# A change to a kernel

A Trainium2 kernel in raw Bass. Each change is traced through the code before it is run; then its result is given, and at the end why.

## The inputs

From the reference program:

~~~python
D_MODEL = 1024
BATCH = 1
SEQ = 512
DEPTH = 1
NSA_HEADS = 8
NSA_KV_GROUPS = 2
NSA_HEAD_DIM = 64
CMP_LEN = 32
CMP_STRIDE = 16
CMP_HIDDEN = 128
SLC_LEN = 64
N_SELECT = 16
WINDOW = 512
Q_BLOCK = 128
FORCE_SCORE = 1e4
HGRN_HEADS = 4
HGRN_KEY_DIM = 128
HGRN_VAL_DIM = 128
HGRN_CHUNK = 64
D_FF = -(-8 * D_MODEL // (3 * 256)) * 256
RMS_EPS = 1e-6
NSA_WIDTH = NSA_HEADS * NSA_HEAD_DIM
NSA_KV_WIDTH = NSA_KV_GROUPS * NSA_HEAD_DIM
HGRN_KEY_WIDTH = HGRN_HEADS * HGRN_KEY_DIM
HGRN_VAL_WIDTH = HGRN_HEADS * HGRN_VAL_DIM
MIX_WIDTH = NSA_WIDTH + HGRN_VAL_WIDTH
IN_SIZES = (NSA_WIDTH,) + (NSA_KV_WIDTH,) * 6 + (3 * NSA_HEADS, HGRN_KEY_WIDTH, HGRN_KEY_WIDTH, HGRN_VAL_WIDTH, HGRN_VAL_WIDTH)
IN_WIDTH = sum(IN_SIZES)
DEPTH_2 = 2
HEAD_DIM = 64
ROPE_THETA = 10000.0
BLOCK = 128
NORM_EPS = 1e-6
NEG_INF = -1e30
DA_HEADS = D_MODEL // (2 * HEAD_DIM)
DA_QK = DA_HEADS * 2 * HEAD_DIM
DA_V = DA_HEADS * 2 * HEAD_DIM
WINDOW_2 = 128
SW_HEADS = D_MODEL // HEAD_DIM
def setup_inputs(seed=0):
    out = dict(first_inputs(seed))
    for name, value in second_inputs(seed + 1).items():
        if name != "x":
            out[name + "_2"] = value
    return out
def setup_inputs(seed=0):
    import zlib
    import numpy as np
    out = dict(_drawn_inputs(seed))
    spreads = {}
    factors = {'norm_mix': 2.956,
     'q_norm': 8.0,
     'k_norm': 8.0,
     'hgrn_o_norm': 5.601,
     'norm_ffn': 3.302,
     'attn_norm_2': 3.063,
     'ffn_norm_2': 3.749,
     'da_q_norm_2': 6.359,
     'da_k_norm_2': 6.313,
     'da_subln_2': 4.28,
     'kv_norm_2': 8.0,
     'k_norm_2': 8.0,
     'sw_q_norm_2': 8.0,
     'sw_sinks_2': 195.788}
    for name, (base, spread) in spreads.items():
        noise = np.random.default_rng([zlib.crc32(name.encode()), seed]).standard_normal(out[name].shape)
        drawn = base * np.exp(spread * noise) if base else spread * noise
        out[name] = jnp.asarray(drawn.astype(out[name].dtype))
    for name, factor in factors.items():
        out[name] = (out[name] * factor).astype(out[name].dtype)
    return out
~~~

## The kernel

This version passes the check below. Parts that the changes do not touch are left out, as marked.

~~~python
from contextlib import ExitStack
import numpy as np
import concourse.bass as bass
from concourse import mybir
F = mybir.dt.float32
R = mybir.dt.float32r
BF = mybir.dt.bfloat16
I32 = mybir.dt.int32
U8 = mybir.dt.uint8
ALU = mybir.AluOpType
ACT = mybir.ActivationFunctionType
AX = mybir.AxisListType
# ... lines 13 to 30 stand in the diff
        self.name, self.u0, self.n, self.x, self.ready, self.banks = name, u0, n, x, ready, banks
        self.kt, self.k0, self.m0, self.ncols, self.per = kt, k0, m0, ncols, per
# ... lines 33 to 72 left out
def plan(ST, n_units):
    P, work, waiting, split = [], [], [], set()
    held = {"dense": 0, "ar": 0}
    done = set()
    def put(*s):
        P.append(s)
        done.add(s)
        if s[0] == "lo" and s[2] == 1:
            split.add(s[1])
# ... lines 82 to 84 left out
    def later(n, fn):
        waiting.append([n, fn])
# ... lines 87 to 98 left out
    def drive(a, b, ratio, gate=lambda: True):
        acc, left = 0.0, True
        while step(a):
            acc += ratio
            while acc >= 1:
                acc -= 1
                if left and gate():
                    left = step(b)
                else:
                    tick()
    def need_unit(u):
        while u not in split:
            put(*work.pop(0))
    def fm(st, evac, lead=1, operand=None):
        st, m = ST[st], 0
        while m < st.n:
# ... lines 115 to 120 left out
            for k in range(st.kt):
                for q in range(g):
                    if operand:
                        operand(k)
# ... lines 125 to 130 stand in the diff
                    yield
            m += g
    def tm(st, evac):
        st = ST[st]
        for ul in range(8 // st.per):
            u = st.u0 + ul
            need_unit(u)
# ... lines 138 to 143 stand in the diff
                tick()
# ... lines 145 to 150 left out
    def qk_norm(st, m, rope):
        put("qsq", st, m)
# ... lines 153 to 160 stand in the diff
            later(10, lambda: put("lazy", lazy))
    def pipeline(name, n):
        for t in range(n + 4):
            for kind, lag in ORDER:
# ... lines 165 to 176 stand in the diff
                        def finish(hd=hd):
                            put("hst", "d", hd)
                            put("om", "do", hd)
                        later(2, finish)
                    if kind == "vl" and name == "s" and s % 8 == 7:
                        put("omc", "so", s // 8)
# ... lines 183 to 189 stand in the diff
                flush()
# ... lines 191 to 227 left out
    prj = fm("in", evac_in, lead=3)
# ... lines 229 to 238 left out
        for kv in range(2):
# ... lines 240 to 265 left out
    att = first_mixer()
    prj = tm("hv", lambda i: put("e_hv", i))
# ... lines 268 to 276 left out
    prj = fm("h3", lambda m: now("e_h", m))
# ... lines 278 to 325 left out
    prj = second_mixer()
# ... lines 327 to 332 left out
    def ffn(f, nxt, lazy):
        for part, n in enumerate(PARTS):
# ... lines 335 to 338 left out
            drain(fm(f"{f}d{part}", lambda m, st=f"{f}d{part}", last=last: residual(st, m, nxt if last else None, lazy),
# ... lines 340 to 342 left out
    drain(tm("dv0", lambda i: put("e_dv", i)))
    drain(tm("dv1", lambda i: put("e_dv", 4 + i)))
    def evac_qk(m):
        cur[0] = m + 1
        qk_norm("qk", m, True)
    state["att"] = pipeline("d", 32)
    state["first_over"] = False
# ... lines 350 to 356 stand in the diff
    put("ns")
    for m in range(8):
        later(14 + 3 * m, lambda m=m: put("xq", m))
    def evac_sq(m):
        cur[0] = m + 1
        qk_norm("sq", m, True)
    drain(fm("ks", lambda m: qk_norm("ks", m, True), lead=2))
    drain(tm("vs", lambda i: put("e_vs", i)))
    flush()
    over[0], cur[0] = 0, 0
# ... lines 367 to 375 left out
class Engine:
    def __init__(self, e, chain):
        self.e, self.chain, self.n, self.had = e, chain, 0, {}
    def wait_ge(self, sem, value):
        if value > self.had.get(id(sem), 0):
            self.e.wait_ge(sem, value)
            self.had[id(sem)] = value
    def then(self, ins):
        self.n += 1
        ins.then_inc(self.chain, 1)
    def settle(self):
        self.wait_ge(self.chain, self.n)
NAMES = (
# ... lines 389 to 400 stand in the diff
    def sbt(name, cols, dt=F):
        return ctx.enter_context(nc.sbuf_tensor(name, [128, cols], dt))
    with ctx:
        XT = sbt("XT", 8 * T)
        hx_only = ExitStack()
        HH = hx_only.enter_context(nc.sbuf_tensor("HH", [128, 8 * T], R))
# ... lines 407 to 415 stand in the diff
        GP = sbt("GP", G_N)
        RC = sbt("RC", T)
        RSN = sbt("RSN", T)
# ... lines 419 to 431 stand in the diff
        bank = [ctx.enter_context(nc.psum_tensor(f"bank{i}", [128, 512], F))[:, :] for i in range(8)]
        S = {name: ctx.enter_context(nc.semaphore("s_" + name)) for name in NAMES}
        def cut(t, n, w=T):
            return [t[:, k * w:(k + 1) * w] for k in range(n)]
# ... lines 436 to 454 stand in the diff
            return P1[:, a * T:a * T + n]
# ... lines 456 to 460 left out
        w1 = [p1(16, 4 * T), p1(20, 4 * T)]
        xc = [p1(32, T), p1(33, T)]
# ... lines 463 to 465 left out
        W2, KC, KCT = P1[:, 37 * T:37 * T + 128], P1[:, 37 * T + 128:37 * T + 192], P1[:, 37 * T + 192:37 * T + 320]
        HG = P1[:, 38 * T:38 * T + 256]
        GT = P1[:, 38 * T + 256:38 * T + 352]
        ra, rk, ri = pb[0:3]
        e2 = [pb[3]] + [CF[:, C_RM:C_RM + T]] * 5
# ... lines 471 to 484 stand in the diff
        gq8 = [LBT[:, 32:33], LBT[:, 33:34], LBT[:, 34:35]]
        scb = [bank[4], bank[5], bank[2]]
        ptb, ob, nb = bank[6], bank[7], bank[3]
        ST, n_units = stages()
        PLAN = plan(ST, n_units)
        units = []
# ... lines 491 to 505 left out
        OP = {f"h{v}": 8 * v for v in range(10)}
        FF = {"f1": 0, "f2": 68, "f3": 136}
        FA = {"f1": 0, "f2": 22, "f3": 44}
        NM = {"in": -2, "qk": 6, "ks": 22, "sq": 24}
        SC = {"n": 0, "d": 64, "s": 128}
# ... lines 511 to 513 left out
        OUT = {n: n + "_o" for n in ("in", "vg", "hv", "h3", "wo", "qk", "do", "ks", "vs", "sq", "so")}
# ... lines 515 to 536 left out
        def out_of(st):
            if st[0] == "f":
                return "ff_o", FF[st[0:2]]
            return OUT[st], 0
        def unit_of(st, m):
# ... lines 542 to 555 stand in the diff
            load_x(0)
            load_x(1)
            load(0)
            load(1)
            for m in range(2, 8):
                load_x(m)
            e.dma_start(CF[:, :], D["c_f"]).then_inc(S["cf"], 16)
# ... lines 563 to 574 stand in the diff
            p.wait_ge(S["outs"], 8 * 16)
        @block.tensor
        def _(e):
            p = Engine(e, None)
            nb_free, ar_free, ar_n = [None], [("h3_o", 11), ("h3_o", 12)], [0]
            def norm_bank(sem, value):
                if nb_free[0]:
                    p.wait_ge(S[nb_free[0][0]], nb_free[0][1])
                nb_free[0] = (sem, value)
            def ar_bank(sem, value):
# ... lines 585 to 587 left out
                ar_free[k] = (sem, value)
                return bank[k]
# ... lines 590 to 596 stand in the diff
                    b = bank[st.banks[i]][:, 0:st.ncols]
                    if k == 0 and name in ("hv", "dv1") and i == 3:
                        norm_bank(*(("hv_o", 4) if name == "hv" else ("dv_o", 8)))
                    elif k == 0 and PRE.get((name, i)):
                        p.wait_ge(S[PRE[name, i][0]], PRE[name, i][1])
                    p.wait_ge(S["op"], OP[st.ready] + k + 1)
                    c, tok = kk * st.ncols, slice(i * 128, (i + 1) * 128)
                    x_h, x_l = hi[st.x][k][:, tok], lo[st.x][k][:, tok]
                    w_h, w_l = w_h[:, c:c + st.ncols], w_l[:, c:c + st.ncols]
# ... lines 606 to 629 left out
                w_h, w_l = w_h[:, k * 128:(k + 1) * 128], w_l[:, k * 128:(k + 1) * 128]
# ... lines 631 to 635 left out
            def lazy(j):
                p.wait_ge(S["cf"], 16)
                p.wait_ge(S["st_acc"], 8 * (j + 1))
                norm_bank("lz_e2", j + 1)
                e.matmul(nb, ones, ACC[:, :], start=True, stop=True).then_inc(S["lz_a"], 1)
# ... lines 641 to 645 left out
            def qst(st, m):
                g = NM[st] + m
# ... lines 648 to 658 stand in the diff
                if kv == 0:
                    p.wait_ge(S["vg_o"], 1)
                else:
                    p.wait_ge(S["c_ge"], 4)
# ... lines 663 to 665 left out
                if q == 3:
                    done.then_inc(S["c_hid"], 1)
            def c_k1(g):
# ... lines 669 to 676 left out
            def c_k2(g):
# ... lines 678 to 691 left out
            def c_sc(i):
# ... lines 693 to 699 left out
                for h in range(8):
                    rows = slice(64 * (h % 2), 64 * (h % 2) + 64)
# ... lines 702 to 705 left out
            def c_tp(i):
# ... lines 707 to 710 left out
                    p.wait_ge(S["c_pt"], i)
# ... lines 712 to 718 stand in the diff
                elif s < 64:
                    first = (("c_m", 8), ("c_m", 8), ("hv_o", 3))[s]
                    p.wait_ge(S[first[0]], first[1])
                elif s < 128:
                    p.wait_ge(S["dv_o"], {4: 1, 5: 2, 2: 7}[(4, 5, 2)[s % 3]])
                else:
                    p.wait_ge(S["vs_o"], 2)
# ... lines 726 to 731 stand in the diff
                if a == "n":
                    h, b, i = nsa(n)
                    rows = slice(64 * (h % 2), 64 * (h % 2) + 64)
                    p.wait_ge(S["in_o"], 4 + h // 2 + 1)
                    p.wait_ge(S["kt"], 4 * (b + 1))
                    scores(n, qtt[h // 2][rows, i * 128:(i + 1) * 128], ktt[b][h // 4][rows, 0:(i + 1) * 128],
# ... lines 738 to 756 stand in the diff
                if g == 0:
                    p.wait_ge(S["c_pt"], 4)
                elif a != "n" and n == 0:
                    p.wait_ge(S["dv_o" if a == "d" else "vs_o"], 3)
                p.wait_ge(S["tc"], g)
                if a == "n":
                    src, blocks = p_n[n % 4], range(n % 4 + 1)
                elif a == "d":
                    src, blocks = p_d[2 * n % 6], range(n % 4 + 1)
                else:
                    src, blocks = p_s[n % 4], (0, 1) if n % 4 else (1,)
# ... lines 768 to 846 left out
            def ob0(h):
# ... lines 848 to 851 left out
                e.matmul(nb[:, 0:128], HV[:, h * 128:(h + 1) * 128], at[:, 0:128], start=True, stop=False,
                         skip_group_check=True)
            def ov(h, n):
                at, s = hx[4 * (h % 2) + 3], hx[12 + (3 * h + n - 1) % 2]
# ... lines 856 to 860 left out
                done.then_inc(S["hg_ov"], 1)
            def hst(a, h):
# ... lines 863 to 866 left out
                else:
# ... lines 868 to 874 stand in the diff
                if name in steps:
                    steps[name](*at)
        @block.scalar
        def _(e):
            p = Engine(e, S["a_chain"])
            sq_free = [None]
            def square_slot(sem, value):
                if sq_free[0]:
                    p.wait_ge(S[sq_free[0][0]], sq_free[0][1])
                sq_free[0] = (sem, value)
            def table(name):
# ... lines 886 to 895 stand in the diff
                    p.wait_ge(S["st_acc"], m - 3)
                e.activation(tmp[m % 4], xt[m], ACT.Square).then_inc(S["st_sq"], 1)
            def res(st, m, nxt):
                if not nxt:
                    return
                sem, base = out_of(st)
                g = {"h2": 8, "h3": 16, "h5": 24, "h6": 32, "h9": 40}[nxt] + m
                p.wait_ge(S[sem], base + ST[st].m0 + m + 1)
                p.wait_ge(S["st_acc"], g)
                e.activation(sqb[0], xt[m], ACT.Square).then_inc(S["st_sq"], 1)
            def lazy(j):
# ... lines 907 to 910 left out
                e.activation(RST[:, :], s, ACT.Exp, scale=-0.5).then_inc(S["lz_rst"], 1)
                p.wait_ge(S["lz_pe"], j + 1)
                e.activation(c, nb[:, 0:8:2], ACT.Ln, bias=eps, scale=1.0 / 1024).then_inc(S["lz_ln"], 1)
                p.wait_ge(S["lz_ln"], j + 1)
# ... lines 915 to 921 stand in the diff
                table("natural_log_exp_and_others")
            def qsq(st, m):
                g = NM[st] + m
                p.wait_ge(S["unit"], unit_of(st, m))
                square_slot("nm_st", g + 1)
                b = ST[st].banks[m % len(ST[st].banks)]
                e.activation(sqb[1], bank[b], ACT.Square).then_inc(S["nm_sq"], 1)
            def qst(st, m):
                g = NM[st] + m
                r = tmp[m % 2]
                p.wait_ge(S["nm_nr"], g + 1)
                p.then(e.activation(r, r, ACT.Ln))
                p.settle()
                e.activation(r, r, ACT.Exp, scale=-0.5).then_inc(S["nm_rs"], 1)
                if st == "in" and m < 4:
                    p.wait_ge(S["in_o"], m + 1)
                    for k in range(4):
# ... lines 939 to 953 stand in the diff
                e.activation(g, g, ACT.Exp, scale=-1.0).then_inc(S["gt_a"], 1)
            def c_ge(kv):
                p.wait_ge(S["c_hid"], kv + 1)
                p.wait_ge(S["zeros"], 4)
                if kv:
                    p.wait_ge(S["c_kmm"], 2)
                for r in range(4):
                    e.activation(HG.rearrange("p (g r n) -> p g r n", g=2, r=4)[:, :, r, 0:31],
                                 bank[4][:, 0:62].rearrange("p (g n) -> p g n", g=2),
                                 ACT.Gelu_apprx_tanh).then_inc(S["c_ge"], 1)
                if kv == 0:
                    table("natural_log_exp_and_others")
            def c_k1(g):
# ... lines 967 to 1019 left out
            def tn(a, n):
# ... lines 1021 to 1025 left out
                e.activation(pts[g % 2][:, 0:w], ptb[:, 0:w], ACT.Copy).then_inc(S["tc"], 1)
            def vl(a, n):
                if a == "n" and n % 16 == 15:
                    p.wait_ge(S["vl"], n + 1)
# ... lines 1030 to 1036 stand in the diff
            def om(st, k):
                if st == "do":
                    p.wait_ge(S["hn"], HN["d"] + k + 1)
# ... lines 1040 to 1046 stand in the diff
                operand_hi("h1", "a", k, OM[:, k * T:(k + 1) * T] if k < 4 else h3[k])
            def bounds():
# ... lines 1049 to 1053 left out
            def e_h(m):
                src = tmp[m % 4] if m >= 4 else h3[m]
# ... lines 1056 to 1101 left out
            def e_gu(f, part, m):
# ... lines 1103 to 1108 left out
                else:
                    x_ = ST[f"{f}d{part}"].x
                    p.wait_ge(S["ff_y"], g + 1)
# ... lines 1112 to 1118 stand in the diff
            for name, *at in PLAN:
                if name in steps:
                    steps[name](*at)
        @block.vector
        def _(e):
            p = Engine(e, S["v_chain"])
# ... lines 1125 to 1131 stand in the diff
                p.wait_ge(S["gp"], 16)
                p.wait_ge(S["unit"], FREE.get(v, 0))
                p.then(e.tensor_scalar(h, xt[m], g, None, ALU.mult))
                p.settle()
                e.scalar_tensor_tensor(lo[x_][m], xt[m], g, h.bitcast(F), ALU.mult, ALU.subtract).then_inc(S["op"], 1)
# ... lines 1137 to 1145 left out
                    e.tensor_scalar(LBT[:, 32 + k:33 + k], GP[:, c:c + 1], f, None, ALU.mult).then_inc(S["gain"], 1)
            def res(st, m, nxt):
                b = bank[ST[st].banks[(ST[st].m0 + m) % len(ST[st].banks)]]
                sem, base = out_of(st)
# ... lines 1150 to 1185 left out
                e.tensor_scalar(ra, ra, -pi, pi, ALU.max, ALU.min).then_inc(S["rope_v"], 1)
# ... lines 1187 to 1190 left out
            def qst(st, m):
# ... lines 1192 to 1198 left out
                e.scalar_tensor_tensor(r, nb, 1.0 / 64, e2[0 if st == "in" else 1], ALU.mult,
                                       ALU.add).then_inc(S["nm_nr"], 1)
                p.wait_ge(S["nm_rs"], g + 1)
                p.wait_ge(S["gain"], 5)
                if st == "in":
                    gc, dst = (GP[:, G_KS + m - 2:G_KS + m - 1], tmp[2 + m % 2]) if m < 4 else (gq8[0], qtt[m - 4])
                elif st == "qk":
                    gc, dst = GP[:, G_DK:G_DK + 1] if m % 2 else gq8[1], tmp[2 + m % 2]
# ... lines 1207 to 1228 stand in the diff
                else:
                    p.wait_ge(S["unit"], ST[st].u0 + 8 // ST[st].per)
                p.wait_ge(S["lz_c"], n)
                return bank[ST[st].banks[i]], LBT[:, 24 + i:25 + i]
            def e_vg(i):
                b, r_ = token_rows("vg", i, 1)
                g = GT[:, i * 24:(i + 1) * 24]
                p.wait_ge(S["zeros"], 4)
# ... lines 1237 to 1243 left out
            def e_hv(i):
                b, r_ = token_rows("hv", i, 1)
                p.wait_ge(S["c_hid"], 2)
                e.tensor_scalar(HV[:, i * T:(i + 1) * T], b, r_, None, ALU.mult).then_inc(S["hv_o"], 1)
            def e_dv(j):
                b, r_ = token_rows("dv0" if j < 4 else "dv1", j % 4, 3)
                c = j % 4 * 1024 + j // 4 * 512
# ... lines 1251 to 1257 stand in the diff
                src = xc[kv][64 * g:64 * g + 64, :].rearrange("p (n l) -> p l n", l=16)
                p.wait_ge(S["in_o"], kv + 1)
                p.wait_ge(S["c_hid"], kv)
# ... lines 1261 to 1265 left out
            def c_k1(g):
# ... lines 1267 to 1354 left out
            def operand_lo(v, x_, k, src):
                p.wait_ge(S["oph"], {"h1": 0, "h4": 8, "h8": 16}[v] + k + 1)
                e.tensor_tensor(lo[x_][k], src, hi[x_][k].bitcast(F), ALU.subtract).then_inc(S["op"], 1)
            def om(st, k):
# ... lines 1359 to 1365 stand in the diff
                l0, l1 = GP[:, G_LB:G_LB + 4], GP[:, G_LB + 4:G_LB + 8]
                p.then(e.tensor_tensor(LBT[:, 0:4], l0, l1, ALU.max))
                p.settle()
                e.tensor_tensor(LBT[:, 4:8], l0, LBT[:, 0:4], ALU.subtract)
                e.tensor_tensor(LBT[:, 8:12], l1, LBT[:, 0:4], ALU.subtract).then_inc(S["lb_v"], 1)
# ... lines 1371 to 1469 left out
                    e.tensor_tensor(dst, dst, h3[h + 8], ALU.mult).then_inc(S["hg_mix"], 1)
            def e_gu(f, part, m):
# ... lines 1472 to 1474 left out
                p.wait_ge(S["unit"], unit_of(f"{f}g{part}", m))
# ... lines 1476 to 1479 left out
                else:
                    x_ = ST[f"{f}d{part}"].x
                    p.wait_ge(S["ff_up"], g + 1)
                    e.tensor_tensor(s, b, s, ALU.mult).then_inc(S["ff_o"], 1)
# ... lines 1484 to 1490 stand in the diff
            for name, *at in PLAN:
                if name in steps:
                    steps[name](*at)
        @block.gpsimd
        def _(e):
            p = Engine(e, S["g_chain"])
            def accumulate(g):
                src = tmp[g % 4] if g < 8 else sqb[0]
# ... lines 1499 to 1510 left out
            def consts():
                p.wait_ge(S["cii"], 16)
                e.tensor_copy(CI[:, :], p1(8, 1024)).then_inc(S["ci"], 1)
                p.wait_ge(S["ci"], 1)
                e.memset(VP, 0.0).then_inc(S["zeros"], 1)
                e.memset(VC, 0.0).then_inc(S["zeros"], 1)
                e.memset(KC, 0.0).then_inc(S["zeros"], 1)
                e.memset(HG, 0.0).then_inc(S["zeros"], 1)
            def qst(st, m):
                if st == "in":
# ... lines 1521 to 1542 stand in the diff
                v, b3, q3 = [a.rearrange("p (n c) -> p n c", c=2 * m) for a in (hx[8 + d % 3], bc, q)]
# ... lines 1544 to 1546 left out
                if m < 64:
                    e.tensor_tensor(v[:, :, m:2 * m], b3[:, :, m:2 * m], edge, ALU.subtract).then_inc(S["hg_sp"], 1)
# ... lines 1549 to 1565 left out
            steps = {"x": x, "res": res, "consts": consts, "qst": qst, "zero": zero, "dec": dec, "wh0": wh0,
# ... lines 1567 to 1570 left out
def constants():
    p = np.arange(128)
    cf = np.zeros((128, C_N), np.float32)
# ... lines 1574 to 1584 stand in the diff
        cf[:, C_MC + 32 * i:C_MC + 32 * i + 32] = np.where(end[None, :] <= t[:, None], 0.0, -1e30)
        cf[:, C_MC + 32 * i + 31] = -1e30
        cf[:, C_VA + i] = t >= 31
# ... lines 1588 to 1592 left out
    cb = np.zeros((128, 640), np.float32)
# ... lines 1594 to 1599 left out
    ci = np.zeros((128, 8 * 128), np.float32)
# ... lines 1601 to 1605 left out
def kernel(**inputs):
# ... lines 1607 to 1616 left out
    cf, cb, ci = constants()
# ... lines 1618 to 1623 left out
    D = {"c_f": cf, "c_b": cb.astype(ml_dtypes.bfloat16), "c_i": ci}
# ... lines 1625 to 1637 left out
    qk = np.stack([qkv[:, 0:1024].reshape(1024, 8, 128), qkv[:, 1024:2048].reshape(1024, 8, 128)], 2)
# ... lines 1639 to 1652 left out
    def line(v):
        return np.broadcast_to(v.reshape(1, -1), (128, v.size))
    lb = a["hgrn_lb_logits"].reshape(2, 4, 128).transpose(2, 0, 1).reshape(128, 8)
    pk = [np.concatenate([a[n][0].T, a[n][0].T], 0) for n in ("cmp_pos_k", "cmp_pos_v")]
    D["gp"] = np.concatenate([
        g8(a["norm_mix"][0]), g8(a["norm_ffn"][0]), g8(a["attn_norm_2"][0]), g8(a["attn_norm_2"][1]),
        g8(a["ffn_norm_2"][0]), g8(a["ffn_norm_2"][1]), g8(a["kv_norm_2"]),
# ... lines 1660 to 1666 stand in the diff
        v = np.ascontiguousarray(v)
        arrays["in_" + name] = v
        aps[name] = nc.dram_tensor("in_" + name, v.shape, mybir.dt.from_np(v.dtype), kind="ExternalInput").ap()
# ... lines 1670 to 1674 left out
~~~

## The check

Each version is built for the chip and then run in the instruction-level simulator with its race detector on. The run must end, and the outputs must be finite and agree with the reference within bounds. A version can fail by a data race, a semaphore race, a deadlock, NaN or inf, wrong values, a read of memory that it has not written, or a refusal by the build. The simulator fills memory that was never written with NaN and refuses most reads of bytes that still belong to an earlier tile.

## Change 1, to the kernel above

~~~diff
--- before.py
+++ after.py
@@ -13,18 +13,18 @@
 T = 512
 EPS = 1e-6
 NSA_PER_PROJ, HGRN_PER_NSA, PROJ_PER_DA, PROJ_PER_SW = 1.3, 0.65, 1.2, 0.25
-DA_LEAD, SW_LEAD = 64, 20
+DA_LEAD, SW_LEAD = 40, 20
 PARTS = (8, 8, 6)
 CH = 1024
-NRAW, NW = 2, 4
+NR, NW = 5, 4
 AHEAD = 8
 ORDER = (("tn", 3), ("sc", 0), ("wt", 1), ("vl", 4))
-C_ID, C_BO, C_ON, C_PM, C_MC, C_VA, C_INV, C_EPS, C_HPI, C_RM = 0, 128, 256, 384, 512, 640, 644, 645, 646, 704
-C_N = 704 + 512
+C_ID, C_BO, C_ON, C_MC, C_VA, C_INV, C_EPS, C_HPI, C_SG, C_RM = 0, 128, 256, 384, 512, 516, 517, 518, 519, 576
+C_N = 576 + 512
 G_MIX, G_FFN, G_AT0, G_AT1, G_F0, G_F1, G_KV = 0, 8, 16, 24, 32, 40, 48
 G_Q, G_KS, G_KW, G_DQ, G_DK, G_SUB, G_SQ, G_SK, G_HO = 56, 57, 58, 59, 60, 61, 62, 63, 64
 G_LB, G_PK, G_PV, G_KC, G_SINK, G_LAM = 65, 73, 105, 137, 201, 217
-G_N = 217 + 256
+G_N = 480
 LAMBDA_INIT = 0.2
 class Stage:
     def __init__(self, name, u0, n, x, ready, banks, kt=8, k0=0, m0=0, ncols=0, per=0):
@@ -125,6 +125,7 @@
                     u = st.u0 + m + q
                     put("tri", st.name, u, k)
                     if k == st.kt - 1:
+                        put("ld", u + NR)
                         queue_split(u + NW)
                         evac(m + q)
                     tick()
@@ -138,6 +139,7 @@
             for t in range(4 * st.per):
                 put("tri", st.name, u, t)
                 if t == 4 * st.per - 1:
+                    put("ld", u + NR)
                     queue_split(u + NW)
                 if ul * st.per + t // 4 == 7:
                     evac(t % 4)
@@ -153,8 +155,22 @@
         def scale():
             now("qst", st, m)
             if rope:
-                later(5, lambda: put("qpm", st, m))
+                put("swp", st, m)
+                later(5, turn)
+        def turn():
+            put("rot", st, m)
+            later(2, split)
+        def split():
+            put("rlo", st, m)
+            stacks.append((st, m))
+            stack()
         later(2, scale)
+    def stack():
+        while stacks:
+            st, m = stacks[0]
+            if st != "ks" and over[0] < (m // 2 if st == "qk" else m) - 1:
+                return
+            put("stk", *stacks.pop(0))
     def residual(st, m, nxt, lazy):
         now("res", st, m, nxt)
         if nxt and m == 7:
@@ -165,12 +181,13 @@
                 if 0 <= t - lag < n:
                     s = t - lag
                     if kind == "sc" and name == "d":
-                        need(("qpm", "qk", 2 * (s // 4) + 1))
+                        need(("stk", "qk", 2 * (s // 4) + 1))
                     if kind == "sc" and name == "s":
-                        need(("qpm", "sq", s // 8))
+                        need(("stk", "sq", s // 8))
                     put(kind, name, s)
                     if kind == "sc" and name == "d" and s % 4 == 3 or kind == "sc" and name == "s" and s % 8 == 7:
                         over[0] += 1
+                        stack()
                     if kind == "vl" and name == "d" and s % 4 == 3:
                         hd = s // 4
                         put("hsq", "d", hd)
@@ -183,7 +200,7 @@
                         put("om", "so", s // 8)
                     yield
     state = {"prj": None, "att": None, "first_over": False}
-    over, cur = [0], [0]
+    over, cur, stacks = [0], [0], []
     def need(s):
         while s not in done:
             if state["first_over"] or not step(state["prj"]):
@@ -350,7 +367,7 @@
     state["prj"] = then_out(fm("qk", evac_qk), "do", "h5", 3)
     for k in range(DA_LEAD):
         step(state["prj"])
-    drive(state["att"], state["prj"], PROJ_PER_DA, lambda: state["first_over"] or cur[0] // 2 <= over[0] + 3)
+    drive(state["att"], state["prj"], PROJ_PER_DA, lambda: state["first_over"] or cur[0] // 2 <= over[0] + 2)
     drain(state["prj"])
     put("zero")
     ffn("f2", "h6", 4)
@@ -389,12 +406,12 @@
     "a_chain v_chain g_chain wh wl unit tm_p "
     "st_sq st_acc lz_a lz_e2 lz_pe lz_rst lz_ln lz_c oph op ff_o ff_up ff_y ff_hi ff_act "
     "in_o vg_o hv_o h3_o h3_t h3_v wo_o dv_o qk_o do_o ks_o vs_o sq_o so_o "
-    "nm_sq nm_st nm_nr nm_rs nm_cs nm_pm nm_rm nm_q rope_v rope_a kt kw gain ci zeros zp "
+    "nm_sq nm_st nm_nr nm_rs nm_cs nm_q nm_hi nm_lo sw0 sw1 qs0 qs1 ks0 ks1 rope_v rope_a kt gain ci zeros zp "
     "gt_v gt_a gt lam_v lam_a lam lb_v lb_a lb ns "
     "c_xb c_hid c_ge c_kmm c_krs c_kn c_ktp c_kc c_vmm c_vc c_sc c_m c_x c_e c_w c_tp c_pt "
     "sc mx ex sk nm tp tc vl n_om s_om hn_sq hn_cp hn_st hn_ln hn_rs hn "
     "hg_k hg_ln hg_b hg_sv hg_sp hg_ex hg_mv hg_mp hg_mm hg_bm hg_at hg_kd hg_ke hg_qe hg_eb hg_kh hg_eq hg_ks "
-    "hg_wi hg_wc hg_ov hg_mix raw0 raw1 gp x0 x1 x2 x3 x4 x5 x6 x7 cf cb pos cii w1k w1v w2 outs"
+    "hg_wi hg_wc hg_ov hg_mix raw0 raw1 raw2 raw3 raw4 gp x0 x1 x2 x3 x4 x5 x6 x7 cf cb pos cii w1k w1v w2 outs"
 ).split()
 def program(nc, D, out):
     ctx = ExitStack()
@@ -407,9 +424,11 @@
         HL = hx_only.enter_context(nc.sbuf_tensor("HL", [128, 8 * T], R))
         hx_only.close()
         HX = sbt("HX", 16 * T)
-        RAW = sbt("RAW", NRAW * CH)
         WH = sbt("WH", NW * CH, R)
-        WL = sbt("WL", NW * CH, R)
+        raw_only = ExitStack()
+        RAW = raw_only.enter_context(nc.sbuf_tensor("RAW", [128, NR * CH], F))
+        raw_only.close()
+        WL = sbt("WL", NR * CH, R)
         CF = sbt("CF", C_N)
         CB = sbt("CB", 128 * 5, BF)
         CI = sbt("CI", 128 * 8, U8)
@@ -419,13 +438,19 @@
         SQB = sbt("SQB", 2 * T)
         ACC = sbt("ACC", T)
         RST = sbt("RST", T)
-        TMP = sbt("TMP", 4 * T)
+        split_only = ExitStack()
+        TMPR = split_only.enter_context(nc.sbuf_tensor("TMPR", [128, 6 * T], R))
+        split_only.close()
+        TMP = sbt("TMP", 6 * T)
         PB = sbt("PB", 6 * T)
         SM = sbt("SM", 256)
         LBT = sbt("LBT", 64)
         first_only = ExitStack()
         P1 = first_only.enter_context(nc.sbuf_tensor("P1", [128, 38 * T + 352], F))
         first_only.close()
+        stacked_only = ExitStack()
+        PR = stacked_only.enter_context(nc.sbuf_tensor("PR", [128, 22 * T], R))
+        stacked_only.close()
         PX = sbt("PX", 22 * T)
         GH = sbt("GH", 8 * T, R)
         GL = sbt("GL", 8 * T, R)
@@ -436,19 +461,19 @@
         ident = CF[:, C_ID:C_ID + 128]
         bones = CF[:, C_BO:C_BO + 128]
         ones = CF[:, C_ON:C_ON + 128]
-        perm = CF[:, C_PM:C_PM + 128]
         eps = CF[:, C_EPS:C_EPS + 1]
         identb = CB[:, 0:128]
         m_fl = CB[:, 128:384]
         m_l = CB[:, 256:384]
         m_ul = CB[:, 384:640]
-        raw = cut(RAW, NRAW, CH)
+        raw = cut(RAW, NR, CH)
         whs = cut(WH, NW, CH)
-        wls = cut(WL, NW, CH)
+        wls = cut(WL, NR, CH)
         hi = {"a": cut(HH, 8), "b": cut(GH, 8)}
         lo = {"a": cut(HL, 8), "b": cut(GL, 8)}
         xt = cut(XT, 8)
-        tmp = cut(TMP, 4)
+        tmp = cut(TMP, 6)
+        nat_hi, nat_lo = cut(TMPR, 6)[2:4], cut(TMPR, 6)[4:6]
         pb = cut(PB, 6)
         sqb = cut(SQB, 2)
         def p1(a, n):
@@ -471,14 +496,16 @@
         hx = cut(HX, 16)
         VD = PX[:, 0:8 * T]
         om2 = [PX[:, (8 + k) * T:(9 + k) * T] for k in range(2)]
-        qr = [PX[:, (10 + k) * T:(11 + k) * T] for k in range(4)]
-        kr = [PX[:, (14 + k) * T:(15 + k) * T] for k in range(4)]
-        p_n, p_d, p_s = pb[0:4], pb[0:4] + [PX[:, (18 + k) * T:(19 + k) * T] for k in range(2)], pb[0:4]
+        qd = [[PR[:, (10 + 2 * s + c) * T:(11 + 2 * s + c) * T] for c in range(2)] for s in range(2)]
+        kd = [[[PR[:, (14 + 4 * s + 2 * c + l) * T:(15 + 4 * s + 2 * c + l) * T] for l in range(2)] for c in range(2)]
+              for s in range(2)]
+        p_n, p_d, p_s = pb[0:4], pb[0:4] + [hx[7], hx[15]], pb[0:4]
         pts = pb[4:6]
-        KW = PX[:, 0:4 * 640].rearrange("p (k t) -> p k t", k=4)
-        VW = PX[:, 5 * T:11 * T].rearrange("p (i k c) -> p i k c", i=4, k=4)
-        OM3 = PX[:, 11 * T:19 * T]
-        qw = [PX[:, (19 + k) * T:(20 + k) * T] for k in range(3)]
+        kw = [PR[:, 5 * l * T:5 * (l + 1) * T].rearrange("p (k t) -> p k t", k=4) for l in range(2)]
+        kw_pad = PX[:, 0:10 * T].rearrange("p (k t) -> p k t", t=640)[:, :, 0:128]
+        VW = PX[:, 10 * T:16 * T].rearrange("p (i k c) -> p i k c", i=4, k=4)
+        om3 = [PX[:, (16 + k) * T:(17 + k) * T] for k in range(2)]
+        qw = [[PR[:, (18 + 2 * s + c) * T:(19 + 2 * s + c) * T] for c in range(2)] for s in range(2)]
         NS = SM[:, 64:80]
         lam = LBT[:, 60:61]
         lp = GP[:, G_LAM:G_LAM + 256]
@@ -542,14 +569,58 @@
             return ST[st].u0 + m + 1
         def nsa(n):
             return n // 8, n // 4 % 2, n % 4
+        def stacked(g):
+            if g < 16:
+                hd = g // 2
+                return (f"ks{hd % 2}", 128 * (hd // 2 + 1)) if g % 2 else (f"qs{hd % 2}", 64 * (hd // 2 + 1))
+            if g < 18:
+                return f"ks{g % 2}", 128 * 5
+            return f"qs{g % 2}", 64 * (4 + (g - 18) // 2 + 1)
         block = ctx.enter_context(nc.Block())
         @block.sync
         def _(e):
             p = Engine(e, None)
             def load(s):
-                if s >= NRAW:
-                    p.wait_ge(S["wl"], 2 * (s - NRAW + 1))
-                e.dma_start(raw[s % NRAW][:, 0:units[s].shape[1]], units[s]).then_inc(S[f"raw{s % NRAW}"], 16)
+                if s >= n_units:
+                    return
+                if s >= NR:
+                    p.wait_ge(S["unit"], s - NR + 1)
+                e.dma_start(raw[s % NR][:, 0:units[s].shape[1]], units[s]).then_inc(S[f"raw{s % NR}"], 16)
+                if s == 6:
+                    e.dma_start(w1[0], D["cmp_w1"][0]).then_inc(S["w1k"], 16)
+                    e.dma_start(w1[1], D["cmp_w1"][1]).then_inc(S["w1v"], 16)
+                    e.dma_start(W2, D["cmp_w2"]).then_inc(S["w2"], 16)
+            def swap(st, m):
+                g = NM[st] + m - 6
+                p.wait_ge(S[OUT[st]], m + 1)
+                if g >= 2:
+                    p.wait_ge(S[stacked(g - 2)[0]], stacked(g - 2)[1])
+                for a in range(0, 128, 32):
+                    b = a + 32 if a % 64 == 0 else a - 32
+                    e.dma_start(tmp[4 + m % 2][a:a + 32, :],
+                                tmp[2 + m % 2][b:b + 32, :]).then_inc(S[f"sw{m % 2}"], 16)
+            def stack(st, m):
+                g = NM[st] + m - 6
+                sem = S[stacked(g)[0]]
+                p.wait_ge(S["nm_lo"], g + 1)
+                if st == "qk" and m >= 4:
+                    p.wait_ge(S["sc"], SC["d"] + 8 * (m // 2 - 1))
+                elif st == "sq" and m >= 2:
+                    p.wait_ge(S["sc"], SC["s"] + 8 * (m - 1))
+                elif st != "qk":
+                    p.wait_ge(S["zp"], 1)
+                for c in range(2):
+                    src = slice(64 * c, 64 * c + 64)
+                    for l, nat in enumerate((nat_hi, nat_lo)):
+                        if st == "sq" or st == "qk" and m % 2 == 0:
+                            dst = qw[m % 2][c] if st == "sq" else qd[m // 2 % 2][c]
+                            e.dma_start(dst[64 * l:64 * l + 64, :].bitcast(F),
+                                        nat[m % 2][src, :].bitcast(F)).then_inc(sem, 16)
+                        else:
+                            dst = kw[l][:, 2 * m + c, 128:640] if st == "ks" else kd[m // 2 % 2][c][l]
+                            for half in range(2):
+                                e.dma_start(dst[64 * half:64 * half + 64, :].bitcast(F),
+                                            nat[m % 2][src, :].bitcast(F)).then_inc(sem, 16)
             def load_x(m):
                 e.dma_start(xt[m], D["xT"][:, m, :]).then_inc(S[f"x{m}"], 16)
             e.dma_start(GP[:, :], D["gp"]).then_inc(S["gp"], 16)
@@ -563,12 +634,12 @@
             e.dma_start(CB[:, :], D["c_b"]).then_inc(S["cb"], 16)
             e.dma_start(ri.bitcast(I32), D["pos"].partition_broadcast(128)).then_inc(S["pos"], 16)
             e.dma_start(p1(8, 1024), D["c_i"]).then_inc(S["cii"], 16)
-            for s in range(2, n_units):
+            for s in range(2, NR):
                 load(s)
-                if s == 6:
-                    e.dma_start(w1[0], D["cmp_w1"][0]).then_inc(S["w1k"], 16)
-                    e.dma_start(w1[1], D["cmp_w1"][1]).then_inc(S["w1v"], 16)
-                    e.dma_start(W2, D["cmp_w2"]).then_inc(S["w2"], 16)
+            steps = {"ld": load, "swp": swap, "stk": stack}
+            for name, *at in PLAN:
+                if name in steps:
+                    steps[name](*at)
             for m in range(8):
                 p.wait_ge(S["ff_o"], FF["f3"] + 60 + m + 1)
                 e.dma_start(out[:, m, :], xt[m]).then_inc(S["outs"], 16)
@@ -590,7 +661,7 @@
             def tri(name, u, t):
                 st = ST[name]
                 p.wait_ge(S["wl"], 2 * (u + 1))
-                w_h, w_l = whs[u % NW], wls[u % NW]
+                w_h, w_l = whs[u % NW], wls[u % NR]
                 if st.per:
                     kk, i = t // 4, t % 4
                     k = (u - st.u0) * st.per + kk
@@ -648,11 +719,6 @@
                 p.wait_ge(S["nm_sq"], g + 1)
                 norm_bank("nm_nr", g + 1)
                 e.matmul(nb, bones, sqb[1], start=True, stop=True).then_inc(S["nm_st"], 1)
-            def qpm(st, m):
-                g = NM[st] + m - 6
-                p.wait_ge(S[OUT[st]], m + 1)
-                norm_bank("nm_rm", g + 1)
-                e.matmul(nb, perm, tmp[2 + m % 2], start=True, stop=True).then_inc(S["nm_pm"], 1)
             def c_hid(kv, q):
                 p.wait_ge(S["c_xb"], 8 * (kv + 1))
                 p.wait_ge(S["w1k" if kv == 0 else "w1v"], 16)
@@ -712,7 +778,7 @@
                 for g in range(2):
                     done = e.transpose(bank[6][:, g * 128:(g + 1) * 128], p_n[i][:, g * 128:(g + 1) * 128], ident)
                 done.then_inc(S["c_tp"], 1)
-            def scores(s, lhs, rhs, mask, mcol, n):
+            def scores(s, lhs, rhs, mask, mcol, n, rhs_lo=None):
                 b = scb[s % 3]
                 if s % 64 >= 3:
                     p.wait_ge(S["ex"], s - 2)
@@ -726,6 +792,8 @@
                     p.wait_ge(S["ex"], 128)
                 p.wait_ge(S["cb"], 16)
                 e.matmul(b[:, 0:n], lhs, rhs, start=True, stop=False, skip_group_check=True)
+                if rhs_lo is not None:
+                    e.matmul(b[:, 0:n], lhs, rhs_lo, start=False, stop=False, skip_group_check=True)
                 e.matmul(b[:, mcol:n], identb, mask, start=False, stop=True,
                          skip_group_check=True).then_inc(S["sc"], 1)
             def sc(a, n):
@@ -738,19 +806,21 @@
                            m_l, i * 128, (i + 1) * 128)
                 elif a == "d":
                     hd, i = n // 4, n % 4
-                    p.wait_ge(S["nm_q"], 2 * hd + 2)
+                    for g in (2 * hd, 2 * hd + 1):
+                        p.wait_ge(S[stacked(g)[0]], stacked(g)[1])
                     for c in range(2):
-                        rows = slice(64 * c, 64 * c + 64)
-                        scores(SC["d"] + 2 * n + c, qr[hd % 4][rows, i * 128:(i + 1) * 128],
-                               kr[hd % 4][rows, 0:(i + 1) * 128], m_l, i * 128, (i + 1) * 128)
+                        scores(SC["d"] + 2 * n + c, qd[hd % 2][c][:, i * 128:(i + 1) * 128],
+                               kd[hd % 2][c][0][:, 0:(i + 1) * 128], m_l, i * 128, (i + 1) * 128,
+                               kd[hd % 2][c][1][:, 0:(i + 1) * 128])
                 else:
                     h, i = n // 4, n % 4
-                    pair, kv, rows = h // 2, h // 4, slice(64 * (h % 2), 64 * (h % 2) + 64)
-                    p.wait_ge(S["nm_q"], 18 + pair + 1)
-                    p.wait_ge(S["kw"], 4 * (kv // 2 + 1))
+                    pair, kv = h // 2, h // 4
+                    for g in (18 + pair, 16 + kv // 2):
+                        p.wait_ge(S[stacked(g)[0]], stacked(g)[1])
                     p.wait_ge(S["zp"], 1)
-                    scores(SC["s"] + n, qw[(2 + pair) % 3][rows, i * 128:(i + 1) * 128],
-                           KW[rows, kv, i * 128:i * 128 + 256], m_ul if i else m_fl, 0, 256)
+                    scores(SC["s"] + n, qw[pair % 2][h % 2][:, i * 128:(i + 1) * 128],
+                           kw[0][:, kv, i * 128:i * 128 + 256], m_ul if i else m_fl, 0, 256,
+                           kw[1][:, kv, i * 128:i * 128 + 256])
             def tn(a, n):
                 g = SP_[a] + n
                 p.wait_ge(S["nm"], g + 1)
@@ -868,7 +938,7 @@
                     b = nb
                     norm_bank("hn_ln", g + 1)
                 e.matmul(b, ones, sqb[1], start=True, stop=True).then_inc(S["hn_st"], 1)
-            steps = {"tri": tri, "lazy": lazy, "qst": qst, "qpm": qpm, "c_hid": c_hid, "c_k1": c_k1, "c_k2": c_k2,
+            steps = {"tri": tri, "lazy": lazy, "qst": qst, "c_hid": c_hid, "c_k1": c_k1, "c_k2": c_k2,
                      "c_v": c_v, "c_sc": c_sc, "c_tp": c_tp, "sc": sc, "tn": tn, "vl": vl, "base": base, "lmm": lmm,
                      "wi": wi, "ob0": ob0, "ov": ov, "hst": hst}
             for name, *at in PLAN:
@@ -886,10 +956,10 @@
                 e.preload_act_table_set(name)
             def split_hi(s, c):
                 a, b = halves(s)[c]
-                p.wait_ge(S[f"raw{s % NRAW}"], 16 * (s // NRAW + 1))
+                p.wait_ge(S[f"raw{s % NR}"], 16 * (s // NR + 1))
                 if s >= NW:
                     p.wait_ge(S["unit"], s - NW + 1)
-                e.activation(whs[s % NW][:, a:b], raw[s % NRAW][:, a:b], ACT.Copy).then_inc(S["wh"], 1)
+                e.activation(whs[s % NW][:, a:b], raw[s % NR][:, a:b], ACT.Copy).then_inc(S["wh"], 1)
             def x(m):
                 p.wait_ge(S[f"x{m}"], 16)
                 if m >= 4:
@@ -915,7 +985,7 @@
                 e.activation(c, c, ACT.Exp, scale=-0.5).then_inc(S["lz_c"], 1)
             def sin():
                 p.wait_ge(S["rope_v"], 1)
-                e.activation(RSN[:, :], ra, ACT.Sin).then_inc(S["rope_a"], 1)
+                e.activation(RSN[:, :], ra, ACT.Sin, scale=CF[:, C_SG:C_SG + 1]).then_inc(S["rope_a"], 1)
                 p.then(e.activation(rk, ra, ACT.Abs))
                 p.settle()
                 e.activation(RC[:, :], rk, ACT.Sin, scale=-1.0, bias=CF[:, C_HPI:C_HPI + 1]).then_inc(S["rope_a"], 1)
@@ -939,15 +1009,9 @@
                         g_, half = k // 2, k % 2
                         e.activation(ktt[m - 2][g_][64 * half:64 * half + 64, :],
                                      tmp[2 + m % 2][64 * g_:64 * g_ + 64, :], ACT.Copy).then_inc(S["kt"], 1)
-            def qpm(st, m):
-                if st != "ks":
-                    return
-                p.wait_ge(S["nm_q"], NM["ks"] - 6 + m + 1)
-                p.wait_ge(S["zp"], 1)
-                for k in range(4):
-                    a, half = k // 2, k % 2
-                    e.activation(KW[64 * half:64 * half + 64, 2 * m + a, 128:640], qw[m][64 * a:64 * a + 64, :],
-                                 ACT.Copy).then_inc(S["kw"], 1)
+            def rot(st, m):
+                p.wait_ge(S["nm_q"], NM[st] + m - 6 + 1)
+                e.activation(nat_hi[m % 2], tmp[m % 2], ACT.Copy).then_inc(S["nm_hi"], 1)
             def e_vg(i):
                 g = GT[:, i * 24:(i + 1) * 24]
                 p.wait_ge(S["gt_v"], i + 1)
@@ -1030,7 +1094,9 @@
                     e.activation(OM[:, n // 16 * T:(n // 16 + 1) * T], ob, ACT.Copy).then_inc(S["n_om"], 1)
             def omc(st, pair):
                 p.wait_ge(S["vl"], SP_["s"] + 8 * (pair + 1))
-                e.activation(OM3[:, pair * T:(pair + 1) * T], ob, ACT.Copy).then_inc(S["s_om"], 1)
+                if pair >= 2:
+                    p.wait_ge(S["op"], OP["h8"] + pair - 1)
+                e.activation(om3[pair % 2], ob, ACT.Copy).then_inc(S["s_om"], 1)
             def operand_hi(v, x_, k, src):
                 p.wait_ge(S["unit"], FREE[v])
                 e.activation(hi[x_][k], src, ACT.Copy).then_inc(S["oph"], 1)
@@ -1040,7 +1106,7 @@
                     operand_hi("h4", "a", k, om2[k % 2])
                 else:
                     p.wait_ge(S["s_om"], k + 1)
-                    operand_hi("h8", "b", k, OM3[:, k * T:(k + 1) * T])
+                    operand_hi("h8", "b", k, om3[k % 2])
             def mix(k):
                 p.wait_ge(S["hg_mix"], 4)
                 p.wait_ge(S["n_om"], 4)
@@ -1112,7 +1178,7 @@
                     p.wait_ge(S["unit"], FREE[f][part])
                     e.activation(hi[x_][k], s, ACT.Copy).then_inc(S["ff_hi"], 1)
             steps = {"table": table, "hi": split_hi, "x": x, "res": res, "lazy": lazy, "sin": sin, "qsq": qsq,
-                     "qst": qst, "qpm": qpm, "e_vg": e_vg, "c_ge": c_ge, "c_k1": c_k1, "c_k2": c_k2, "c_v": c_v,
+                     "qst": qst, "rot": rot, "e_vg": e_vg, "c_ge": c_ge, "c_k1": c_k1, "c_k2": c_k2, "c_v": c_v,
                      "c_sm": c_sm, "c_tp": c_tp, "sc": sc, "tn": tn, "vl": vl, "omc": omc, "om": om, "mix": mix,
                      "bounds": bounds, "lam": lam_, "e_h": e_h, "lv0": lv0, "dec": dec, "wh0": wh0, "wi": wi,
                      "hsq": hsq, "hst": hst, "e_gu": e_gu}
@@ -1125,7 +1191,7 @@
             def split_lo(s, c):
                 a, b = halves(s)[c]
                 p.wait_ge(S["wh"], 2 * s + c + 1)
-                e.tensor_tensor(wls[s % NW][:, a:b], raw[s % NRAW][:, a:b], whs[s % NW][:, a:b].bitcast(F),
+                e.tensor_tensor(wls[s % NR][:, a:b], raw[s % NR][:, a:b], whs[s % NW][:, a:b].bitcast(F),
                                 ALU.subtract).then_inc(S["wl"], 1)
             def scaled(m, g0, v, x_):
                 g, h = GP[:, g0 + m:g0 + m + 1], hi[x_][m]
@@ -1207,22 +1273,22 @@
                 else:
                     gc, dst = GP[:, G_SK:G_SK + 1] if st == "ks" else gq8[2], tmp[2 + m % 2]
                 if st != "in" and g - 6 >= 2:
-                    p.wait_ge(S["nm_pm"], g - 6 - 1)
-                    p.wait_ge(S["nm_cs"], g - 6 - 1)
+                    p.wait_ge(S[stacked(g - 8)[0]], stacked(g - 8)[1])
                 e.scalar_tensor_tensor(dst, b, gc, r, ALU.mult, ALU.mult).then_inc(S[OUT[st]], 1)
-            def turned(st, m):
-                if st == "qk":
-                    return (kr if m % 2 else qr)[m // 2 % 4]
-                return qw[m] if st == "ks" else qw[(2 + m) % 3]
-            def qpm(st, m):
+            def rot(st, m):
                 g = NM[st] + m - 6
-                r, dst = tmp[m % 2], turned(st, m)
-                p.wait_ge(S["nm_pm"], g + 1)
+                c, s = tmp[m % 2], tmp[4 + m % 2]
+                p.wait_ge(S[f"sw{m % 2}"], 64 * (g // 2 + 1))
                 p.wait_ge(S["rope_a"], 2)
-                e.tensor_tensor(r, nb, RSN[:, :], ALU.mult).then_inc(S["nm_rm"], 1)
-                p.wait_ge(S["nm_rm"], g + 1)
+                p.then(e.tensor_tensor(s, s, RSN[:, :], ALU.mult))
+                p.settle()
                 p.wait_ge(S["nm_cs"], g + 1)
-                e.tensor_tensor(dst, dst, r, ALU.add).then_inc(S["nm_q"], 1)
+                e.tensor_tensor(c, c, s, ALU.add).then_inc(S["nm_q"], 1)
+            def rlo(st, m):
+                g = NM[st] + m - 6
+                p.wait_ge(S["nm_hi"], g + 1)
+                e.tensor_tensor(nat_lo[m % 2], tmp[m % 2], nat_hi[m % 2].bitcast(F),
+                                ALU.subtract).then_inc(S["nm_lo"], 1)
             def token_rows(st, i, n):
                 if i < 3:
                     p.wait_ge(S["tm_p"], TM[st] + i + 1)
@@ -1251,7 +1317,7 @@
                 e.tensor_scalar(VD[:, c:c + 512], b, r_, None, ALU.mult).then_inc(S["dv_o"], 1)
             def e_vs(i):
                 b, r_ = token_rows("vs", i, 5)
-                p.wait_ge(S["zp"], 1)
+                p.wait_ge(S["zp"], 3)
                 e.tensor_scalar(VW[:, i, :, 64:128], b[:, 0:256].rearrange("p (k c) -> p k c", k=4), r_, None,
                                 ALU.mult).then_inc(S["vs_o"], 1)
             def c_xb(kv, g, par):
@@ -1359,7 +1425,7 @@
                 if st == "do":
                     operand_lo("h4", "a", k, om2[k % 2])
                 else:
-                    operand_lo("h8", "b", k, OM3[:, k * T:(k + 1) * T])
+                    operand_lo("h8", "b", k, om3[k % 2])
             def mix(k):
                 operand_lo("h1", "a", k, OM[:, k * T:(k + 1) * T] if k < 4 else h3[k])
             def bounds():
@@ -1484,7 +1550,7 @@
                     p.wait_ge(S["ff_hi"], g + 1)
                     e.tensor_tensor(lo[x_][k], s, hi[x_][k].bitcast(F), ALU.subtract).then_inc(S["ff_act"], 1)
             steps = {"lo": split_lo, "x": x, "xq": xq, "consts": consts, "res": res, "lazy": lazy, "rope": rope,
-                     "sin": sin, "xc": xc_, "qst": qst, "qpm": qpm, "e_vg": e_vg, "e_hv": e_hv, "e_dv": e_dv,
+                     "sin": sin, "xc": xc_, "qst": qst, "rot": rot, "rlo": rlo, "e_vg": e_vg, "e_hv": e_hv, "e_dv": e_dv,
                      "e_vs": e_vs, "c_xb": c_xb, "c_k1": c_k1, "c_sm": c_sm, "sc": sc, "wt": wt, "om": om, "mix": mix,
                      "bounds": bounds, "lam": lam_, "ns": ns, "e_h": e_h, "lv0": lv0, "base": base, "dec": dec,
                      "lmm": lmm, "wh0": wh0, "wh1": wh1, "hst": hst, "e_gu": e_gu}
@@ -1521,22 +1587,13 @@
                     return
                 p.wait_ge(S[OUT[st]], m + 1)
                 p.wait_ge(S["rope_a"], 2)
-                if st == "qk":
-                    dst, hd = (kr if m % 2 else qr)[m // 2 % 4], m // 2
-                    p.wait_ge(S["sc"], SC["d"] + 8 * (hd - 3))
-                elif st == "ks":
-                    dst = qw[m]
-                else:
-                    dst = qw[(2 + m) % 3]
-                    if m in (1, 2):
-                        p.wait_ge(S["kw"], 4 * m)
-                    elif m >= 3:
-                        p.wait_ge(S["sc"], SC["s"] + 8 * (m - 2))
-                e.tensor_tensor(dst, tmp[2 + m % 2], RC[:, :], ALU.mult).then_inc(S["nm_cs"], 1)
+                e.tensor_tensor(tmp[m % 2], tmp[2 + m % 2], RC[:, :], ALU.mult).then_inc(S["nm_cs"], 1)
             def zero():
                 p.wait_ge(S["vl"], SP_["s"])
                 p.wait_ge(S["op"], OP["h4"] + 8)
-                e.memset(PX[:, 0:11 * T], 0.0).then_inc(S["zp"], 1)
+                e.memset(kw_pad, 0.0).then_inc(S["zp"], 1)
+                for c in (0, 128):
+                    e.memset(VW[:, :, :, c:c + 64], 0.0).then_inc(S["zp"], 1)
             def dec(h, lv):
                 d, m = 7 * h + lv, 1 << lv
                 bc, q = hx[4 * (h % 2)], h3[4 + h]
@@ -1574,11 +1631,7 @@
     cf[:, C_ID:C_ID + 128] = np.eye(128)
     cf[:, C_BO:C_BO + 128] = (p[:, None] // 64) == (p[None, :] // 64)
     cf[:, C_ON:C_ON + 128] = 1.0
-    for d in range(128):
-        if d % 64 < 32:
-            cf[d + 32, C_PM + d] = -1.0
-        else:
-            cf[d - 32, C_PM + d] = 1.0
+    cf[:, C_SG] = np.where(p % 64 < 32, -1.0, 1.0)
     end = np.arange(32) * 16 + 31
     for i in range(4):
         t = i * 128 + p
@@ -1660,7 +1713,7 @@
         col(a["q_norm"][0]), col(a["k_norm"][0, 1]), col(a["k_norm"][0, 2]), col(a["da_q_norm_2"][0]),
         col(a["da_k_norm_2"][0]), col(a["da_subln_2"][0]), col(a["sw_q_norm_2"][0]), col(a["k_norm_2"]),
         col(a["hgrn_o_norm"][0]), lb, pk[0], pk[1], line(a["k_norm"][0, 0]), line(a["sw_sinks_2"][0]),
-        line(a["da_lambda_2"][0])], 1)
+        line(a["da_lambda_2"][0]), np.zeros((128, G_N - 473), np.float32)], 1)
     nc = _bacc.Bacc("TRN2", target_bir_lowering=False, num_devices=1)
     arrays, aps = {}, {}
     for name, v in D.items():
~~~

### Trace

1. The diff in order.
 - Constants: `DA_LEAD` 64→40, `NR = 5`, CF repacked (`C_SG` added, permutation dropped), `G_N` 480.
 - Plan: `ld`, `swp`, `rot`, `rlo`, `stk` steps, a `stacks` list, gate `over + 2`.
 - Semaphores: 11 added, 3 removed.
 - Buffers: RAW lies over WL, TMPR over a 6-slot TMP, PR over PX. `qd/kd/kw/qw/om3/VW` are remapped, and `p_d` takes `hx[7]`, `hx[15]`.
 - Sync: plan-driven loads, rotary swap and stacking DMAs.
 - Tensor: `wls[u % NR]`, optional `rhs_lo`, new waits in `sc`.
 - Scalar: signed sine, `rot`, `omc` wait.
 - Vector: in-place `split_lo`, `rot`, `rlo`, `zp` 3.
 - GpSimd: cosine product into `tmp[m % 2]`, three zero memsets.
 - Host: sign column, padding.

2. Space. RAW+WL goes from 8192+16384 bytes to 20480, which is -4096. TMP gains 2*2048 = +4096. CF falls by 128*4 = -512 and GP gains 28. Net -484 bytes. PR is 22T like PX, and P1 still spans 22+8+8 = 38T plus 352. Semaphores grow by 8 to about 140 of the 256 on the core, of which some are reserved.

3. Does the weight ring race now that raw and low share bytes? Load 5 waits `unit >= 1`, so unit 0's matmuls have read `wls[0]`. `split_hi(5)` waits `raw0 >= 32`. `split_lo(5)` waits `wh >= 11`, then reads and writes the same half element by element. A later half of the high split reads different columns. Unit 7 uses raw2 at 32, and load 7 waits `unit >= 3`. At the end `s >= n_units` returns. `ld` for u+5 is put before the split of u+4, whose load came one unit earlier. No wait can be met by another load of the slot.

4. The rotary chain, g=0. Vector writes `tmp[2]` (`qk_o`). GpSimd writes `tmp[0]` after `OUT`, so the vector's read of `r` is over. Sync's four DMAs fill `tmp[4]`, 64 on `sw0`, and `rot` waits 64. It multiplies, settles, waits `nm_cs`, adds and raises `nm_q`. Scalar copies `tmp[0]` into `nat_hi[0]`, which is `tmp[2]`. Both readers of `tmp[2]` finished through `sw0` and `nm_cs`. `rlo` waits `nm_hi` and writes `nat_lo[0]`, which is `tmp[4]`, whose reader fed `nm_q`. Every read-after-write has a semaphore, which the Trainium skill's VectorE page demands even on one engine.

5. Reuse at g=2. The swap and the normalised write both wait `stacked(0)` = (`qs0`, 64). But `r = tmp[0]` is written before that wait; can scalar's `rot` still be reading it? `rlo(0)` comes 9 ticks after its evacuation, while m=2's `qst` comes 16 and more ticks after. The vector queue has therefore passed `nm_hi >= 1`. In ks only two m exist, on different parities, and `flush` follows.

6. Counts. A q stack is 2*2 DMAs = 64, a k stack 2*2*2 = 128. Head 6 q: `qs0` 64*4 = 256. ks m=0: `ks0` 128*5 = 640. sq m=7: `qs1` 64*(4+3+1) = 512. Swaps: g%2 equals m%2 since 0, 16 and 18 are even, and swap g+2 waits `stacked(g)`, after `rot` has waited. Stack hd+2 waits scores of hd, whose tensor waits are past. The DMA page's warning about two transfers sharing a semaphore is met by waiting on full totals with the next group held back.

7. Can sync block itself, with `swp(g)` ahead of `stk(g-2)`? The first 40 steps evacuate m=0..4. `stk` 0..3 need over >= 0. The gate at cur=5 gives 2 <= 2, so m=5 runs; cur=6 gives 3 <= 2, false. After head 0, over=1 releases `stk` 4 and 5, and m=6, 7 run. `swp(8)` needs `stk(6)`, hence over 2; cur=8 demands 4 <= over+2, the same. An ungated `need` for head h runs to about m=2h+2, whose stack needs over >= h, which holds. For sq, `swp(m)` needs over >= m-3. The gate is left out, but the old slot wait `8 * (m - 2)` needed over >= m-2, so the new need is looser.

8. Stacks against readers. For m=4, sync waits `SC["d"] + 8`, all eight scores of head 0, before refilling `qd[0]`; m=5 refills `kd[0]`. m=14 waits 48, heads 0..5. For sq m=2 the wait is SC+8, pair 0. The plan places them after the matching scores.

9. Arithmetic. lhs rows are q_hi over q_lo; each rhs holds k_hi twice or k_lo twice, so four products sum to q·k. The old -1 for d%64<32 becomes scale -1 inside Sin; the source is row d+32. Sin is odd and `ra` is clipped symmetrically. `C_SG` lies in the same CF load as the already used `C_HPI`. Columns: MC 384..511, VA 512..515, then 516..519, RM 576..1087. GP is 473+7 = 480.

10. Does `p_d` in `hx[7]`/`hx[15]` clash? HX lies over HH and HL, so these are `hi["a"][7]` and `lo["a"][7]`. `om("do", k)` writes `hi["a"][k]` while qk projections still run, so qk must not be reading "a"; earlier "a" matmuls precede the d scores on the in-order tensor queue. Slot 7 is written only by `om("do", 7)`, which waits head 7's norm, hence all its `vl` and transposes. Closed by that wait.

11. The last region. `zero` waits all d `vl` and `OP["h4"] + 8`, so VD, om2, qd and kd are dead. Pads are columns 0..127 of 8 rows of 640. VW spans 10T..16T, with zeroed parts 0..63 and 128..191; `e_vs` fills 64..127 after `zp >= 3`. ks and sq stacks wait `zp >= 1`; their bytes are outside VW. om3 is 16T..18T, qw 18T..22T. `omc(2)` waits `OP["h8"] + 1`, the low split of pair 0, put earlier.

12. Legality. The stacking DMAs bitcast both ends to float32, so no cast is asked of the sync queue. The bytes were rounded by writes to R views; whether the builder accepts matmul operands whose last writer was a plain copy or the pad memset is not settled by the Trainium skill. The compute operands that the change adds start at partition 0, and its partition moves are done by DMA.

13. No race, count mismatch or cycle came out. The riskiest access is the reuse of `tmp[2..5]` as natural-layout splits, closed by `p.wait_ge(S[stacked(g - 8)[0]], stacked(g - 8)[1])` and the matching wait in `swap`. The forecast is a pass, with some residue on the float32r operand rule and the unprinted lines.

Verdict before the run: it passes the check (chance of passing: 79 in 100).

### Result

The version read memory that it had not written, or went out of bounds.

~~~text
RuntimeError: Attempt to read data for sbuf tensor PR (id: 28) accessed memory that's potentially conflicting with
  - PX (line 419, 
~~~

## Trying a fix

The message, cut after `PX (line 419, `, refuses a read through `PR` of bytes still held by `PX`; 28 is PR's id and line 419 likely `sbt`'s allocation. Change 1 makes `kw` a view of `PR` but `kw_pad` a view of `PX`. `zero` writes columns 0..127 of all eight 640-column rows through PX; the stacking DMAs rewrite only 128..639 through PR. At `i = 0`, `scores` reads `kw[0][:, kv, 0:256]`, whose first 128 columns still belong to PX. `qd`, `kd` and `qw` are written through PR before use, and `VW` and `om3` keep PX. The pads need a write through PR. An `ACT.Copy` into an R view, as in `rot`, supplies it without adding a plain fp32 memset to matmul operands; stacking and scores then wait for it.

~~~diff
--- before.py
+++ after.py
@@ -504,4 +504,5 @@
         kw = [PR[:, 5 * l * T:5 * (l + 1) * T].rearrange("p (k t) -> p k t", k=4) for l in range(2)]
         kw_pad = PX[:, 0:10 * T].rearrange("p (k t) -> p k t", t=640)[:, :, 0:128]
+        kw_pad_r = PR[:, 0:10 * T].rearrange("p (k t) -> p k t", t=640)[:, :, 0:128]
         VW = PX[:, 10 * T:16 * T].rearrange("p (i k c) -> p i k c", i=4, k=4)
         om3 = [PX[:, (16 + k) * T:(17 + k) * T] for k in range(2)]
@@ -609,5 +610,5 @@
                     p.wait_ge(S["sc"], SC["s"] + 8 * (m - 1))
                 elif st != "qk":
-                    p.wait_ge(S["zp"], 1)
+                    p.wait_ge(S["zp"], 4)
                 for c in range(2):
                     src = slice(64 * c, 64 * c + 64)
@@ -818,5 +819,5 @@
                     for g in (18 + pair, 16 + kv // 2):
                         p.wait_ge(S[stacked(g)[0]], stacked(g)[1])
-                    p.wait_ge(S["zp"], 1)
+                    p.wait_ge(S["zp"], 4)
                     scores(SC["s"] + n, qw[pair % 2][h % 2][:, i * 128:(i + 1) * 128],
                            kw[0][:, kv, i * 128:i * 128 + 256], m_ul if i else m_fl, 0, 256,
@@ -1013,4 +1014,7 @@
                 p.wait_ge(S["nm_q"], NM[st] + m - 6 + 1)
                 e.activation(nat_hi[m % 2], tmp[m % 2], ACT.Copy).then_inc(S["nm_hi"], 1)
+            def zero():
+                p.wait_ge(S["zp"], 3)
+                e.activation(kw_pad_r, kw_pad, ACT.Copy).then_inc(S["zp"], 1)
             def e_vg(i):
                 g = GT[:, i * 24:(i + 1) * 24]
@@ -1179,5 +1183,5 @@
                     e.activation(hi[x_][k], s, ACT.Copy).then_inc(S["ff_hi"], 1)
             steps = {"table": table, "hi": split_hi, "x": x, "res": res, "lazy": lazy, "sin": sin, "qsq": qsq,
-                     "qst": qst, "rot": rot, "e_vg": e_vg, "c_ge": c_ge, "c_k1": c_k1, "c_k2": c_k2, "c_v": c_v,
+                     "qst": qst, "rot": rot, "zero": zero, "e_vg": e_vg, "c_ge": c_ge, "c_k1": c_k1, "c_k2": c_k2, "c_v": c_v,
                      "c_sm": c_sm, "c_tp": c_tp, "sc": sc, "tn": tn, "vl": vl, "omc": omc, "om": om, "mix": mix,
                      "bounds": bounds, "lam": lam_, "e_h": e_h, "lv0": lv0, "dec": dec, "wh0": wh0, "wi": wi,
~~~

Three increments come from `zero` on GpSimd and the fourth from the scalar copy that waits for them, so `zp >= 4` means the pads belong to `PR`. The in-place copy across names has the pattern of `split_lo`, which ran before this point. `put("zero")` follows the attention drain, so the scalar wait should close no cycle. No space is added. What remains is a second fault in the sliding-window part or later, which the run never reached. Chance of passing: 77 in 100.

The patched version passed the check.

The pass confirms the cause: with the pads rewritten under `PR`, the read is accepted. The copy stores the same zeros on the same bytes, so it only quiets the check; the patched version was not run on a chip. It adds waits: scalar waits at `zero`, stacking now waits for the `VW` memsets too, and stacking and scores wait for the copy. The raised wait in `stack` was not tested alone; its columns are disjoint from the pads.

## Why change 1 failed

The simulator counts bytes as belonging to the tensor name that last wrote them; this is inferred from the check's description, the message and the passing repair. The old kernel was protected because `KW = PX[:, 0:4 * 640]` and `e.memset(PX[:, 0:11 * T], 0.0)` share one name. By the code, a chip would have read correct zeros before the repair, since the tensor queue already waited `zp >= 1`.

The trace in hindsight. Step 11 missed the fault at "Pads are columns 0..127 of 8 rows of 640." The extent is right, and the step checked order and overlap with VW, but it assumed that any write to those bytes serves a read through PR. The lines that define `kw` and `kw_pad` stand next to each other with different names. Listing the writer of each column range under PR would have left 0 to 127 with none.

Step 12 came near, naming "the pad memset", but asked only about the float32r operand rule. The build had accepted the change, so that doubt was not this fault; the patched version, which writes the pads through an R view, does not settle it for a memset under PR. Step 13 then placed the risk in `tmp[2..5]`, where `nat_hi` and `nat_lo` are written and read under TMPR, and its forecast of a pass was wrong. The space total of step 2 and the semaphore totals of step 6 hold, and the patched version keeps them.

To carry over. When a change splits a buffer into two tensor names over the same bytes, list for every read each column range and the name it was last written under, zeroed padding included, because this simulator refuses most reads of bytes last written under the other name.
